# A change to a kernel

A Trainium2 kernel in raw Bass for eight cores. Each change is traced through the code before it is run; then its result is given, and at the end why.

## The inputs

From the reference program:

~~~python
D_MODEL = 1024
BATCH = 1
SEQ = 2048
DEPTH = 1
CHUNK = 64
Q_BLOCK = 128
D_MIX = D_MODEL
SB_HEAD_DIM = 64
SB_HEADS = (D_MIX // 2) // SB_HEAD_DIM
SB_W = SB_HEADS * SB_HEAD_DIM
MLA_V_DIM = 64
MLA_HEADS = (D_MIX - SB_W) // MLA_V_DIM
MLA_W = MLA_HEADS * MLA_V_DIM
MLA_NOPE_DIM = 64
MLA_ROPE_DIM = 32
MLA_QK_DIM = MLA_NOPE_DIM + MLA_ROPE_DIM
MLA_Q_RANK = (3 * D_MODEL) // 8
MLA_KV_RANK = D_MODEL // 4
ROPE_BASE = 10000.0
IN_SPLITS = (SB_W, SB_W, SB_W, MLA_Q_RANK, MLA_KV_RANK, MLA_ROPE_DIM)
D_IN = sum(IN_SPLITS)
D_FF = 4 * D_MODEL
LN_EPS = 1e-5
RMS_EPS = 1e-6
DEEPNORM_ALPHA = (2.0 * DEPTH) ** 0.25
DEEPNORM_BETA = (8.0 * DEPTH) ** -0.25
N_MOD = 6
kernel_name = "hybrid_sb_mla_deepnorm_adaln_block"
_drawn_inputs = setup_inputs
def setup_inputs(seed: int = 0) -> dict:
    key = jax.random.key(seed)
    ks = jax.random.split(key, 24)
    f32 = jnp.float32
    nrm = lambda k, shape, s: jax.random.normal(k, shape, f32) * s
    L, D = DEPTH, D_MODEL
    x = jax.random.normal(ks[0], (BATCH, SEQ, D), f32)
    c = jax.random.normal(ks[1], (BATCH, D), f32)
    ln_in_g = 1.0 + nrm(ks[2], (D,), 0.02)
    ln_in_b = nrm(ks[3], (D,), 0.02)
    w_ada = nrm(ks[4], (L, D, N_MOD * D), 0.1 * D ** -0.5)
    b_ada = nrm(ks[5], (L, N_MOD * D), 0.02)
    w_in_qk = nrm(ks[6], (L, D, 2 * SB_W), D ** -0.5)
    w_in_v = nrm(ks[7], (L, D, SB_W), D ** -0.5) * DEEPNORM_BETA
    w_in_lat = nrm(ks[8], (L, D, MLA_Q_RANK + MLA_KV_RANK + MLA_ROPE_DIM), D ** -0.5)
    w_in = jnp.concatenate([w_in_qk, w_in_v, w_in_lat], axis=-1)
    q_norm_g = 1.0 + nrm(ks[9], (L, MLA_Q_RANK), 0.02)
    kv_norm_g = 1.0 + nrm(ks[10], (L, MLA_KV_RANK), 0.02)
    w_uq = nrm(ks[11], (L, MLA_Q_RANK, MLA_HEADS * MLA_QK_DIM), MLA_Q_RANK ** -0.5)
    w_uk = nrm(ks[12], (L, MLA_KV_RANK, MLA_HEADS * MLA_NOPE_DIM), MLA_KV_RANK ** -0.5)
    w_uv = nrm(ks[13], (L, MLA_KV_RANK, MLA_HEADS * MLA_V_DIM), MLA_KV_RANK ** -0.5) * DEEPNORM_BETA
    w_ukv = jnp.concatenate([w_uk, w_uv], axis=-1)
    w_o = nrm(ks[14], (L, D_MIX, D), D_MIX ** -0.5) * DEEPNORM_BETA
    ln1_g = 1.0 + nrm(ks[15], (L, D), 0.02)
    ln1_b = nrm(ks[16], (L, D), 0.02)
    w_up = nrm(ks[17], (L, D, D_FF), D ** -0.5)
    w_down = nrm(ks[18], (L, D_FF, D), D_FF ** -0.5) * DEEPNORM_BETA
    ln2_g = 1.0 + nrm(ks[19], (L, D), 0.02)
    ln2_b = nrm(ks[20], (L, D), 0.02)
    return {"x": x, "c": c, "ln_in_g": ln_in_g, "ln_in_b": ln_in_b,
            "w_ada": w_ada, "b_ada": b_ada, "w_in": w_in,
            "q_norm_g": q_norm_g, "kv_norm_g": kv_norm_g, "w_uq": w_uq, "w_ukv": w_ukv,
            "w_o": w_o, "ln1_g": ln1_g, "ln1_b": ln1_b,
            "w_up": w_up, "w_down": w_down, "ln2_g": ln2_g, "ln2_b": ln2_b}
def setup_inputs(seed=0):
    import zlib
    import numpy as np
    out = dict(_drawn_inputs(seed))
    spreads = {}
    factors = {'ln_in_b': 2.769,
     'q_norm_g': 8.0,
     'kv_norm_g': 8.0,
     'w_uq': 3.2,
     'ln1_g': 2.744,
     'ln1_b': 2.737,
     'ln2_g': 2.84,
     'ln2_b': 2.95}
    for name, (base, spread) in spreads.items():
        noise = np.random.default_rng([zlib.crc32(name.encode()), seed]).standard_normal(out[name].shape)
        drawn = base * np.exp(spread * noise) if base else spread * noise
        out[name] = __import__('jax').numpy.asarray(drawn.astype(out[name].dtype))
    for name, factor in factors.items():
        out[name] = (out[name] * factor).astype(out[name].dtype)
    return out
~~~

## The kernel

This version passes the check below. Parts that the changes do not touch are left out, as marked.

~~~python
from contextlib import ExitStack
import numpy as np
import concourse.bass as bass
from concourse import mybir
ALU = mybir.AluOpType
ACT = mybir.ActivationFunctionType
AX = mybir.AxisListType
F32 = mybir.dt.float32
F32R = mybir.dt.float32r
CORES = 8
P = 128
SEQ = 2048
# ... lines 13 to 15 left out
TG = 512
# ... lines 17 to 20 left out
HD = 64
ROPE = 32
QK = HD + ROPE
SBW = HEADS * HD
# ... lines 25 to 27 left out
KV = KV_RANK // P
# ... lines 29 to 33 left out
SB_SCALE = HD ** -0.5
MLA_SCALE = QK ** -0.5
# ... lines 36 to 39 left out
class Chain:
    def __init__(self, eng, sem):
        self.eng, self.sem, self.n = eng, sem, 0
    def step(self, instruction):
        self.n += 1
        instruction.then_inc(self.sem, 1)
        self.eng.wait_ge(self.sem, self.n)
class Scope:
# ... lines 48 to 51 left out
    def __exit__(self, *exc):
        self.ctx.__exit__(*exc)
        if self.sems and exc[0] is None:
            self.nc.clear_and_free_semaphores(self.sems)
            self.nc.all_engine_barrier()
    def sb(self, name, shape, dtype=F32):
        return self.ctx.enter_context(self.nc.sbuf_tensor(f"{self.phase}_{name}", shape, dtype))
    def psum(self, name, shape):
        return self.ctx.enter_context(self.nc.psum_tensor(f"{self.phase}_{name}", shape, F32))
    def sem(self, name):
        self.sems.append(self.nc.alloc_semaphore(f"{self.phase}_{name}"))
        return self.sems[-1]
    def block(self):
        return self.ctx.enter_context(self.nc.Block())
def at_least(eng, sem, count):
    if count > 0:
        eng.wait_ge(sem, count)
# ... lines 69 to 76 left out
def refine_rsqrt(nc, own, rstd, var, root, tmp):
# ... lines 78 to 80 left out
    own.step(nc.vector.scalar_tensor_tensor(out=rstd, in0=tmp, scalar=1.5, in1=rstd, op0=ALU.add, op1=ALU.mult))
def key_columns(T, i):
    return T["w_in"].rearrange("(k p) n -> p k n", p=P)[:, :, SBW + i * P:SBW + (i + 1) * P]
def phase_begin(nc, T, R, A):
# ... lines 85 to 87 left out
    F_RING = A["h_f"].shape[1]
    with Scope(nc, "b") as s:
# ... lines 90 to 99 left out
        ps, ps_t = A["ps"], A["ps_t"]
# ... lines 101 to 118 left out
        def _(sp):
            sp.dma_start(cols[:, :], T["cols"]).then_inc(const_loaded, 16)
            sp.dma_start(R["ident"][:, :], T["ident"]).then_inc(const_loaded, 16)
# ... lines 122 to 143 left out
        def _(act):
# ... lines 145 to 151 left out
            nc.scalar.activation(A["wl_h"][:, lat_rows(0), :], lat_raw[:, lat_rows(0), :], ACT.Copy).then_inc(lat_high, 1)
            act.wait_ge(offset_made, 1)
            for t in range(4):
                nc.scalar.activation(x[:, t, :], x[:, t, :], ACT.Identity, bias=offset[:, t:t + 1], scale=rstd[:, t:t + 1]).then_inc(xhat_made, 1)
            act.wait_ge(lat_loaded[1], 16)
            nc.scalar.activation(A["wl_h"][:, lat_rows(1), :], lat_raw[:, lat_rows(1), :], ACT.Copy).then_inc(lat_high, 1)
            def weight_high(i):
                act.wait_ge(raw_loaded[i], 16)
                nc.scalar.activation(A["wk_h"][:, :, i * P:(i + 1) * P], weight_raw(i), ACT.Copy).then_inc(w_high, 1)
            for k in range(KD):
# ... lines 162 to 164 left out
                nc.scalar.activation(h_f[:, k % F_RING, :], ps_t[:, k % 2, :, :].rearrange("p a b -> p (a b)"), ACT.Identity, bias=R["b1"][:, k:k + 1], scale=R["g1"][:, k:k + 1]).then_inc(turn_read, 1)
                act.wait_ge(turn_read, k + 1)
                nc.scalar.activation(h_h[:, k, :], h_f[:, k % F_RING, :], ACT.Copy).then_inc(turn_high, 1)
# ... lines 168 to 179 left out
        def _(dve):
# ... lines 181 to 187 left out
            own.step(nc.vector.tensor_scalar(first_bias[:, KD:2 * KD], cols[:, ADA_AT + KD:ADA_AT + 2 * KD], 1.0, None, ALU.add))
            own.step(nc.vector.tensor_tensor(first_bias[:, 0:KD], first_bias[:, KD:2 * KD], cols[:, LNB_AT:LNB_AT + KD], ALU.mult))
            own.step(nc.vector.tensor_tensor(first_bias[:, 0:KD], first_bias[:, 0:KD], cols[:, ADA_AT:ADA_AT + KD], ALU.add))
# ... lines 191 to 195 left out
            nc.vector.tensor_scalar(var[:, :], moments[:, :, 1], LN_EPS, None, ALU.add).then_inc(var_made, 1)
# ... lines 197 to 200 left out
            for j in range(KD):
# ... lines 202 to 206 left out
                scale = R["mod"][:, SCALE1, j:j + 1]
                shift = R["mod"][:, SHIFT1, j:j + 1]
                nc.vector.tensor_scalar(R["g1"][:, j:j + 1], scale, first_bias[:, KD + j:KD + j + 1], cols[:, LNG_AT + j:LNG_AT + j + 1], ALU.add, ALU.mult)
                own.step(nc.vector.tensor_scalar(shift, shift, first_bias[:, j:j + 1], None, ALU.add))
                nc.vector.scalar_tensor_tensor(out=R["b1"][:, j:j + 1], in0=scale, scalar=cols[:, LNB_AT + j:LNB_AT + j + 1], in1=shift, op0=ALU.mult, op1=ALU.add).then_inc(mod_made, 1)
# ... lines 212 to 215 left out
        def _(pe):
            def turn(k):
                at_least(pe, turn_read, k - 1)
                for t in range(4):
                    mm = pe.transpose(ps_t[:, k % 2, t, :], x[:, t, k * P:(k + 1) * P], R["ident"][:, :])
# ... lines 221 to 241 left out
def load_head_keys(eng, W, R, L, h):
    eng.dma_start(head_keys(R, L, h).bitcast(F32), W["k"][h]).then_inc(R["k_loaded"][h % KEY_RING], 16)
def load_pair_values(eng, W, R, L, pair):
    side, at = pair // 4, pair % 4
    source = W["v"][side][:, at * 2 * P:(at + 1) * 2 * P].rearrange("(b p) n -> p b n", p=P)
    eng.dma_start(L["vpair"][:, pair % VALUE_RING, :, :].bitcast(F32), source).then_inc(R["v_loaded"][pair % VALUE_RING], 16)
def phase_keys(nc, T, W, R, A):
# ... lines 249 to 251 left out
    OWN_G, OQ, OLAT, OPAIR, OROT, OWN_JOBS = NG, 0, 4, 6, 10, 12
# ... lines 253 to 255 left out
    F_RING = A["h_f"].shape[1]
    with Scope(nc, "k") as s:
# ... lines 258 to 269 left out
        vals = s.sb("vals", [P, 2, HEADS, 2 * HD], F32R)
# ... lines 271 to 276 left out
        ps, ps_t = A["ps"], A["ps_t"]
# ... lines 278 to 368 left out
        def _(sp):
            def piece(n):
# ... lines 371 to 373 left out
                if before >= 0:
                    if weight_of(before) is None:
# ... lines 376 to 379 left out
                if i is None:
# ... lines 381 to 461 left out
        def _(act):
            def weight_high(i):
# ... lines 464 to 471 left out
                nc.scalar.activation(weight_target(i, True), weight_raw(i), ACT.Copy).then_inc(w_high, 1)
            def slice_high(g, k):
# ... lines 474 to 478 left out
                nc.scalar.activation(high_of(g, k), h_f[:, read(g, k) % F_RING, 0:columns_of(g)], ACT.Copy).then_inc(turn_high, 1)
            def rotary_high(g):
# ... lines 481 to 483 left out
                flat = ps_t[0:ROPE, u % 2, :, :].rearrange("p a b -> p (a b)")
                nc.scalar.activation(rot[2 * ROPE:3 * ROPE, :], flat, ACT.Copy)
                nc.scalar.activation(rot[0:ROPE, :], flat, ACT.Copy).then_inc(turn_high, 1)
            def key_high(g, j):
# ... lines 488 to 490 left out
                nc.scalar.activation(keys[0:HD, q % 2, 0, :], ps[0:HD, j % BANKS, :], ACT.Copy)
                nc.scalar.activation(keys[HD:P, q % 2, 1, :], ps[HD:P, j % BANKS, :], ACT.Copy).then_inc(job_high, 1)
            def value_high(g, j):
# ... lines 494 to 496 left out
                nc.scalar.activation(vals[:, r % 2, :, 0:HD], ps[:, j % BANKS, :].rearrange("p (h n) -> p h n", h=HEADS), ACT.Copy).then_inc(job_high, 1)
            def query_high(j):
# ... lines 499 to 502 left out
                to = queries_at(j)
                scale = 1.0 if j < OLAT else -MLA_SCALE
                for half in range(2):
                    rows = slice(half * HD, (half + 1) * HD)
                    other = slice((1 - half) * HD, (2 - half) * HD)
                    nc.scalar.activation(to[other, half, 0:OWN], ps[rows, j % BANKS, 0:OWN], ACT.Copy, scale=scale)
                    out = nc.scalar.activation(to[rows, half, 0:OWN], ps[rows, j % BANKS, 0:OWN], ACT.Copy, scale=scale)
# ... lines 510 to 558 left out
            for j in range(OROT, OWN_JOBS):
# ... lines 560 to 562 left out
                nc.scalar.activation(vals[:, r % 2, 0:2, :].rearrange("p a b -> p (a b)"), junk[:, 0:OWN], ACT.Copy).then_inc(job_high, 1)
# ... lines 564 to 589 left out
        def _(dve):
            own = Chain(dve, dve_own)
            def slice_read(g, k):
# ... lines 593 to 595 left out
                to = h_f[:, v % F_RING, 0:columns_of(g)]
                source = ps_t[:, u % 2, :, :].rearrange("p a b -> p (a b)")[:, 0:columns_of(g)]
                if k < KD:
                    step = nc.vector.tensor_scalar(to, source, R["g1"][:, k:k + 1], R["b1"][:, k:k + 1], ALU.mult, ALU.add)
                else:
                    gain = (QG_AT if g == OWN_G else KVG_AT) + k - KD
                    step = nc.vector.tensor_scalar(to, source, cols[:, gain:gain + 1], None, ALU.mult)
                step.then_inc(turn_read, 1)
            def rotary_low(g):
                u = turn(g, KD + KV)
                dve.wait_ge(turn_high, u + 1)
                nc.vector.tensor_tensor(rot[ROPE:2 * ROPE, :], ps_t[0:ROPE, u % 2, :, :].rearrange("p a b -> p (a b)"), rot[0:ROPE, :].bitcast(F32), ALU.subtract).then_inc(turn_read, 1)
            def latent_scale(g, width):
                own.step(nc.vector.tensor_scalar(lvar[:, :], ssq[:, :], 1.0 / width, RMS_EPS, ALU.mult, ALU.add))
# ... lines 610 to 612 left out
            def normalise_latents(g):
# ... lines 614 to 621 left out
                own.step(nc.vector.tensor_tensor(lat[:, :, KV_RANK:LATW], lat[:, :, KV_RANK:LATW], turned_rope[:, :, :], ALU.add))
                dve.sem_inc(latn_made, 1)
            def key_low(g, j):
                q = pair_slot(g, j)
                dve.wait_ge(job_high, g * JOBS + j + 1)
                nc.vector.tensor_tensor(keys[HD:P, q % 2, 0, :], ps[0:HD, j % BANKS, :], keys[0:HD, q % 2, 0, :].bitcast(F32), ALU.subtract)
                nc.vector.tensor_tensor(keys[0:HD, q % 2, 1, :], ps[HD:P, j % BANKS, :], keys[HD:P, q % 2, 1, :].bitcast(F32), ALU.subtract).then_inc(job_low, 1)
            def value_low(g, j):
                r = value_slot(g, j)
                dve.wait_ge(job_high, g * JOBS + j + 1)
                nc.vector.tensor_tensor(vals[:, r % 2, :, HD:2 * HD], ps[:, j % BANKS, :].rearrange("p (h n) -> p h n", h=HEADS), vals[:, r % 2, :, 0:HD].bitcast(F32), ALU.subtract).then_inc(job_low, 1)
            def query_low(j):
                to = queries_at(j)
                dve.wait_ge(job_high, OWN_G * JOBS + j + 1)
                for half in range(2):
                    rows = slice(half * HD, (half + 1) * HD)
                    other = slice((1 - half) * HD, (2 - half) * HD)
                    high = to[rows, half, 0:OWN].bitcast(F32)
                    scale = 1.0 if j < OLAT else -MLA_SCALE
                    nc.vector.scalar_tensor_tensor(out=to[other, half, OWN:2 * OWN], in0=ps[rows, j % BANKS, 0:OWN], scalar=scale, in1=high, op0=ALU.mult, op1=ALU.subtract)
                    out = nc.vector.scalar_tensor_tensor(out=to[rows, half, OWN:2 * OWN], in0=ps[rows, j % BANKS, 0:OWN], scalar=scale, in1=high, op0=ALU.mult, op1=ALU.subtract)
# ... lines 643 to 651 left out
            for g in range(NG):
# ... lines 653 to 670 left out
                own.step(nc.vector.tensor_scalar(var[:, :], moments[:, :, 1], LN_EPS, None, ALU.add))
# ... lines 672 to 691 left out
            for m in (SHIFT2, GATE1, SCALE2):
                nc.vector.scalar_tensor_tensor(out=R["mod"][:, m, :], in0=R["mod"][:, m, :], scalar=0.0 if m == SHIFT2 else 1.0, in1=cols[:, ADA_AT + m * KD:ADA_AT + (m + 1) * KD], op0=ALU.add, op1=ALU.add)
            own.step(nc.vector.scalar_tensor_tensor(out=R["mod"][:, GATE2, :], in0=R["mod"][:, GATE2, :], scalar=1.0, in1=cols[:, ADA_AT + GATE2 * KD:ADA_AT + (GATE2 + 1) * KD], op0=ALU.add, op1=ALU.add))
            nc.vector.tensor_tensor(R["g2"][:, :], R["mod"][:, SCALE2, :], cols[:, LN1G_AT:LN1G_AT + KD], ALU.mult)
            own.step(nc.vector.tensor_tensor(R["b2"][:, :], R["mod"][:, SCALE2, :], cols[:, LN1B_AT:LN1B_AT + KD], ALU.mult))
            own.step(nc.vector.tensor_tensor(R["b2"][:, :], R["b2"][:, :], R["mod"][:, SHIFT2, :], ALU.add))
# ... lines 698 to 713 left out
            for j in range(OROT, OWN_JOBS):
# ... lines 715 to 719 left out
                own.step(nc.vector.tensor_tensor(junk[:, 0:OWN], first, second, ALU.add))
# ... lines 721 to 724 left out
        def _(pe):
            def turn_place(u):
                at_least(pe, turn_read, u - 1)
                return ps_t[:, u % 2]
            def turn_slice(g, k):
                at_least(pe, xhat_made, 4 * g if g < OWN_G else 4 * (NG - 1) + OT)
                to = turn_place(turn(g, k))
                for t in range(columns_of(g) // P):
                    mm = pe.transpose(to[:, t, :], x[:, t, k * P:(k + 1) * P], R["ident"][:, :])
                mm.then_inc(turned, 1)
            def turn_latents(g):
                pe.wait_ge(latn_made, g + 1)
                for k in range(KV):
                    to = turn_place(turn(g, KD + k))
                    for t in range(4):
                        mm = pe.transpose(to[:, t, :], lat[:, t, k * P:(k + 1) * P], R["ident"][:, :])
                    mm.then_inc(turned, 1)
            def turn_rotary(g):
                to = turn_place(turn(g, KD + KV))
                for t in range(4):
                    mm = pe.transpose(to[0:ROPE, t, :], lat[:, t, KV_RANK:KV_RANK + ROPE], R["ident"][:, :])
# ... lines 746 to 796 left out
                for k in range(KD):
                    if m == 0:
                        pe.wait_ge(turn_low, read(OWN_G, k) + 1)
                    mm = products(pe, out, wk_h[:, k, cs], wk_l[:, k, cs], h_h[:, k, 0:OWN], h_l[:, k, 0:OWN], k == 0, k == KD - 1)
                mm.then_inc(job_done, 1)
            pe.wait_ge(w_low, OWN_U)
            for t in range(OT):
                rows = slice(t * P, (t + 1) * P)
                out = open_job(OWN_G, OLAT + t)[:, 0:Q_RANK]
                for k in range(KD):
                    mm = products(pe, out, h_h[:, k, rows], h_l[:, k, rows], wv_h[:, k, 0:Q_RANK], wv_l[:, k, 0:Q_RANK], k == 0, k == KD - 1)
                mm.then_inc(job_done, 1)
            pe.wait_ge(latn_made, NG + 1)
            for k in range(KQ):
                to = turn_place(turn(OWN_G, KD + k))
                for t in range(OT):
                    at = t * Q_RANK + k * P
                    mm = pe.transpose(to[:, t, :], own_lat[:, at:at + P], R["ident"][:, :])
                mm.then_inc(turned, 1)
            pe.wait_ge(w_low, WEIGHTS)
            pe.wait_ge(turn_low, read(OWN_G, KD + KQ))
            def up(out, piece):
                cs = slice(piece * P, (piece + 1) * P)
                for k in range(KQ):
                    mm = products(pe, out, own_up(wk_h, k)[:, cs], own_up(wk_l, k)[:, cs], high_of(OWN_G, KD + k), low_of(OWN_G, KD + k), k == 0, k == KQ - 1)
                return mm
            for j in range(OPAIR, OROT):
                up(open_job(OWN_G, j)[:, 0:OWN], j - OPAIR).then_inc(job_done, 1)
            for j in range(OROT, OWN_JOBS):
                out = open_job(OWN_G, j)
# ... lines 827 to 833 stand in the diff
    CROSS, BOTTOM, TOP = range(3)
    X, B = "X", "B"
    UNITS = [(0, X)]
    for head in range(HEADS):
        UNITS += [(head, j) for j in (2, 1, 0)]
        if head + 1 < HEADS:
            UNITS.append((head + 1, X))
        UNITS.append((head, B))
# ... lines 842 to 847 stand in the diff
        sq = R["hq"]
        mask = s.sb("mask", [P, TG + 3 * P], F32R)
        keep = s.sb("keep", [P, KEEP_RING, TG])
        sig = s.sb("sig", [P, SIG_RING, TG])
        left_x, left_a, left_b = (s.sb(n, [P, count * STEP + 1]) for n, count in (("left_x", 1), ("left_a", 3), ("left_b", 1)))
        half = s.sb("half", [P, 2])
        w = s.sb("w", [P, W_RING, TG])
        split = s.sb("split", [P, SPLIT_RING, 4, 2, P], F32R)
# ... lines 856 to 861 stand in the diff
        mask_raw = w[:, 0:2, :].rearrange("p a b -> p (a b)")[:, 0:TG + 3 * P]
        ps_z = s.psum("ps_z", [P, Z_BANKS, TG])
        ps_t = s.psum("ps_t", [P, T_BANKS, 4, P])
        ps_y = s.psum("ps_y", [P, 2, 2, 2, P])
# ... lines 866 to 872 stand in the diff
        wo_loaded = s.sem("wo_loaded")
        block = s.block()
        def left_of(n):
            _, kind = UNITS[n]
            if kind == X:
                return left_x, 0
# ... lines 879 to 884 stand in the diff
        def _(sp):
            sp.dma_start(mask_raw, T["sb_mask"]).then_inc(mask_loaded, 16)
            sp.dma_start(chunks, T["chunk_of_key"][:, 0:3 * TG]).then_inc(table_loaded, 16)
            sp.dma_start(chunks_more, T["chunk_of_key"][:, 3 * TG:SEQ]).then_inc(table_loaded, 16)
            sp.dma_start(mask_q, T["mask_own"]).then_inc(table_loaded, 16)
            def load_keys(h):
                if h >= KEY_RING:
                    sp.wait_ge(z_done, LAST_OF[h - KEY_RING] + 1)
                load_head_keys(sp, W, R, L, h)
            def load_values(pair):
                if pair >= VALUE_RING:
                    sp.wait_ge(pv_done, LAST_OF[2 * (pair - VALUE_RING) + 1] + 1)
                load_pair_values(sp, W, R, L, pair)
            load_values(0)
            load_keys(2)
            load_keys(3)
            load_values(1)
            sp.dma_start(L["krot"][0:3 * ROPE, :].bitcast(F32), W["rot"]).then_inc(l_loaded, 16)
            for part in range(3):
                rows = W["qr"][part // 2].rearrange("(h p) q -> p h q", p=ROPE)
                sp.dma_start(L["mq_r"][part * ROPE:(part + 1) * ROPE, :, :].bitcast(F32), rows).then_inc(l_loaded, 16)
            sp.dma_start(L["mq"][:, :, :].bitcast(F32), W["q"][HEADS:2 * HEADS].rearrange("h p t -> p h t")).then_inc(l_loaded, 16)
            load_keys(4)
            load_keys(5)
            load_values(2)
            load_keys(6)
            load_keys(7)
            for i in range(2):
                sp.dma_start(F["down_raw"][:, i, :, :], output_rows(T, i)).then_inc(wo_loaded, 16)
            load_values(3)
            load_keys(HEADS)
            load_keys(HEADS + 1)
            load_values(4)
            sp.wait_ge(l_loaded, 16 * 5)
            sp.wait_ge(wo_loaded, 16 * 2)
        @block.scalar
        def _(act):
            act.wait_ge(mask_loaded, 16)
            nc.scalar.activation(mask[:, :], mask_raw, ACT.Copy).then_inc(mask_made, 1)
# ... lines 924 to 929 stand in the diff
                if 0 <= n < N:
                    act.wait_ge(z_done, n + 1)
                    at_least(act, left_made, n - KEEP_RING + 1)
                    nc.scalar.activation(keep[:, n % KEEP_RING, :], ps_z[:, n % Z_BANKS, :], ACT.Sigmoid, scale=-SB_SCALE).then_inc(keep_made, 1)
                n = k - HIGH
                if 0 <= n < N:
                    act.wait_ge(turned, n + 1)
                    at_least(act, pv_done, n - SPLIT_RING + 1)
                    nc.scalar.activation(split[:, n % SPLIT_RING, :, 0, :], ps_t[:, n % T_BANKS, :, :], ACT.Copy).then_inc(high_made, 1)
                n = k - KEEP
# ... lines 940 to 945 stand in the diff
                    at_least(act, y_sum_made, h)
                    nc.scalar.activation(y_low[:, :, :, :], ps_y[HD:P, h % 2, :, :, :], ACT.Copy).then_inc(y_low_made, 1)
        @block.vector
        def _(dve):
            dve.wait_ge(table_loaded, 48)
            for h in range(HEADS):
                step = nc.vector.tensor_copy(L["mq_r"][3 * ROPE:P, h, :], mask_q)
            step.then_inc(table_made, 1)
            for rows, of in ((slice(0, HALF), 0), (slice(HALF, P), 1)):
                nc.vector.memset(half[rows, of:of + 1], 1.0)
                step = nc.vector.memset(half[rows, 1 - of:2 - of], 0.0)
            step.then_inc(half_made, 1)
            dve.wait_ge(ones_made, 1)
            for k in range(N + Y_LOW + 1):
                n = k - SCAN
                if 0 <= n < N:
                    h, kind = UNITS[n]
                    to, at = left_of(n)
                    dve.wait_ge(keep_made, n + 1)
                    if kind == X:
                        at_least(dve, edge_made, 2 * h)
                    elif kind == B:
                        dve.wait_ge(edge_made, 2 * h + 2)
                    else:
                        dve.wait_ge(edge_made, 2 * h + 1)
                    at_least(dve, left_made, n)
                    if (h - 1, kind) in UNITS:
                        at_least(dve, w_made, UNITS.index((h - 1, kind)) + 1)
                    if kind == 1 and h:
                        dve.wait_ge(w_made, UNITS.index((h - 1, 0)) + 1)
# ... lines 976 to 997 stand in the diff
                    from_, at = left_of(n)
                    pool.wait_ge(left_made, n + 1)
                    if kind == X:
                        at_least(pool, w_made, UNITS.index((h - 1, 2)) + 1 if h else 0)
                        nc.gpsimd.tensor_scalar(left_a[:, 3 * STEP:3 * STEP + 1], left_x[:, 0:1], half[:, 0:1], half[:, 1:2], ALU.mult, ALU.add).then_inc(edge_made, 1)
                    elif kind == 2:
                        at_least(pool, w_made, LAST_OF[h - 1] + 1 if h else 0)
                        nc.gpsimd.tensor_scalar(left_b[:, STEP:STEP + 1], left_x[:, 0:1], half[:, 1:2], half[:, 0:1], ALU.mult, ALU.add).then_inc(edge_made, 1)
                    pool.wait_ge(sig_made, n + 1)
                    if n < 2:
                        pool.wait_ge(mask_made, 1)
                    at_least(pool, turned, n - W_RING + 1)
                    nc.gpsimd.tensor_tensor(w[:, n % W_RING, :], sig[:, n % SIG_RING, :], from_[:, at + 1:at + STEP + 1], ALU.mult).then_inc(w_made, 1)
        @block.tensor
        def _(pe):
            def masked(out, variant):
                ident = mask[:, TG + variant * P:TG + (variant + 1) * P]
                return pe.matmul(out, ident, mask[:, 0:TG], start=False, stop=True, skip_group_check=True)
            def scores(n):
                h, kind = UNITS[n]
                pe.wait_ge(k_loaded[h % KEY_RING], 16 * (h // KEY_RING + 1))
                at_least(pe, sig_made, n - Z_BANKS + 1)
                out = ps_z[:, n % Z_BANKS, :]
                keys = head_keys(R, L, h)
                if kind == X:
                    for part in range(2):
                        pe.matmul(out, sq[:, h, part * OWN:part * OWN + P], keys[:, TG:2 * TG], start=part == 0, stop=False, skip_group_check=True)
                    for part in range(2):
                        at = part * OWN + P
                        pe.matmul(out[0:HALF, :], sq[:, h, at:at + HALF], keys[:, 3 * TG:4 * TG], start=part == 0, stop=False, skip_group_check=True)
                    masked(out, CROSS).then_inc(z_done, 1)
                    return
                tile, j = (0, 0) if kind == B else (1, kind)
                for part in range(2):
                    at = part * OWN + tile * P
                    mm = pe.matmul(out, sq[:, h, at:at + P], keys[:, j * TG:(j + 1) * TG], start=part == 0, stop=part == 1 and kind in (0, 1), skip_group_check=True)
                if kind == B:
                    mm = masked(out, TOP)
                elif kind == 2:
                    mm = masked(out, BOTTOM)
# ... lines 1038 to 1050 stand in the diff
                    pe.wait_ge(v_loaded[h // 2 % VALUE_RING], 16 * (h // 2 // VALUE_RING + 1))
                    pe.matmul(out, zeros[:, 0:P], zeros[:, :], start=True, stop=False, skip_group_check=True)
                def value(block):
                    return L["vpair"][:, h // 2 % VALUE_RING, block, (h % 2) * P:(h % 2 + 1) * P]
                for b in range(4):
                    weights = split[:, n % SPLIT_RING, b, :, :]
                    if kind == X:
                        pe.matmul(out[:, 1, :, 0:HALF], value(12 + b), weights[:, :, 0:HALF], start=False, stop=False, skip_group_check=True)
                        mm = pe.matmul(out[:, 0, :, HALF:P], value(4 + b), weights[:, :, HALF:P], start=False, stop=False, skip_group_check=True)
                    else:
                        tile, j = (0, 0) if kind == B else (1, kind)
                        mm = pe.matmul(out[:, tile, :, :], value(4 * j + b), weights, start=False, stop=kind == B and b == 3, skip_group_check=True)
                mm.then_inc(pv_done, 1)
            def warm(count):
                for _ in range(count):
                    pe.matmul(ps_y[:, 1, 0, :, :], zeros[:, 0:P], zeros[:, 0:2 * P], start=True, stop=True, skip_group_check=True)
            pe.wait_ge(zeros_made, 1)
# ... lines 1068 to 1073 stand in the diff
                if k < N:
                    scores(k)
# ... lines 1076 to 1081 stand in the diff
def phase_latent_attention(nc, W, R, L):
    A0, A1, A2, B, X, INV = range(6)
    UNITS = 5
    TURNS = 6
    SPLIT_RING = 4
    HALF = P // 2
    with Scope(nc, "m") as s:
        vpair = L["vpair"]
        mq, mq_r, krot = L["mq"], L["mq_r"], L["krot"]
        w_a = s.sb("w_a", [P, 2, 3 * TG])
        w_x, w_b = s.sb("w_x", [P, 2, TG]), s.sb("w_b", [P, 2, TG])
        split = s.sb("split", [P, SPLIT_RING, 4, 2, P], F32R)
        half = s.sb("half", [P, 2])
        least = s.sb("least", [P, 2, 3])
        sums = s.sb("sums", [P, 2, 3])
        total = s.sb("total", [P, 2])
        inverse = s.sb("inverse", [P, 2])
        diagonal = s.sb("diagonal", [P, 2, P])
        shares = s.sb("shares", [P, 2, P])
        y_low = s.sb("y_low", [HD, 2, 2, P])
        y_sum = s.sb("y_sum", [P, 2, 2, P])
        y_all = s.sb("y_all", [P, 2, P])
        ps_s = s.psum("ps_s", [P, UNITS, TG])
        ps_t = s.psum("ps_t", [P, 2, 4, P])
        ps_y = s.psum("ps_y", [P, 2, 2, P])
        k_loaded, v_loaded = R["k_loaded"], R["v_loaded"]
        half_made = s.sem("half_made")
        a_done, x_done, b_done = s.sem("a_done"), s.sem("x_done"), s.sem("b_done")
        a_least, x_least, b_least = s.sem("a_least"), s.sem("x_least"), s.sem("b_least")
        a_bias, x_bias, b_bias = s.sem("a_bias"), s.sem("x_bias"), s.sem("b_bias")
        a_exp, x_exp, b_exp = s.sem("a_exp"), s.sem("x_exp"), s.sem("b_exp")
        turned, high_made, low_made, shares_made = s.sem("turned"), s.sem("high_made"), s.sem("low_made"), s.sem("shares_made")
        pv_done, y_low_made, y_sum_made, y_all_made, y_made = (s.sem(n) for n in ("pv_done", "y_low_made", "y_sum_made", "y_all_made", "y_made"))
        total_made, inverse_made, diagonal_made = s.sem("total_made"), s.sem("inverse_made"), s.sem("diagonal_made")
        block = s.block()
        def rows_of(h):
            return slice(h % 2 * HD, (h % 2 + 1) * HD)
# ... lines 1119 to 1142 left out
        def _(act):
            def high(h, u):
                n = h * UNITS + u
                act.wait_ge(turned, h * TURNS + u + 1)
                at_least(act, pv_done, n - SPLIT_RING + 1)
                nc.scalar.activation(split[:, n % SPLIT_RING, :, 0, :], ps_t[:, u % 2, :, :], ACT.Copy).then_inc(high_made, 1)
            def exponential(h, to, scores, column, bias_made, done):
# ... lines 1150 to 1152 left out
                nc.scalar.activation(to, scores, ACT.Exp, bias=least[:, h % 2, column:column + 1], scale=-1.0, accum_out=sums[:, h % 2, column:column + 1]).then_inc(done, 1)
            for k in range(HEADS + 2):
                if made(k - 2):
                    act.wait_ge(turned, (k - 2) * TURNS + INV + 1)
                    at_least(act, y_made, k - 3)
                    nc.scalar.activation(shares[rows_of(k - 2), :, :], ps_t[0:HD, INV % 2, 0:2, :], ACT.Copy).then_inc(shares_made, 1)
                    act.wait_ge(pv_done, (k - 1) * UNITS)
                    at_least(act, y_sum_made, k - 2)
                    nc.scalar.activation(y_low[:, :, :, :], ps_y[HD:P, :, :, :], ACT.Copy).then_inc(y_low_made, 1)
# ... lines 1162 to 1176 left out
        def _(pool):
            pool.wait_ge(half_made, 1)
            for k in range(1, HEADS + 2):
                if made(k - 1):
# ... lines 1181 to 1186 left out
                    nc.gpsimd.tensor_scalar(total[:, 0:1], sums[:, h % 2, 1:2], half[:, 0:1], sums[:, h % 2, 0:1], ALU.mult, ALU.add)
                    nc.gpsimd.tensor_scalar(total[:, 1:2], sums[:, h % 2, 1:2], half[:, 1:2], sums[:, h % 2, 2:3], ALU.mult, ALU.add).then_inc(total_made, 1)
                if made(k - 2):
# ... lines 1190 to 1192 left out
                    pool.wait_ge(y_sum_made, h + 1)
                    nc.gpsimd.tensor_tensor(y_all[rows, :, :], y_sum[rows, :, 0, :], y_sum[rows, :, 1, :], ALU.add).then_inc(y_all_made, 1)
                    pool.wait_ge(y_all_made, h + 1)
                    pool.wait_ge(shares_made, h + 1)
                    to = R["y"][rows, 4 + h // 2, :].rearrange("p (a b) -> p a b", a=2)
                    nc.gpsimd.tensor_tensor(to, y_all[rows, :, :], shares[rows, :, :], ALU.mult).then_inc(y_made, 1)
                if made(k - 1):
                    at_least(pool, y_made, k - 1)
                    pool.wait_ge(inverse_made, k)
                    at_least(pool, turned, (k - 2) * TURNS + INV + 1 if k > 1 else 0)
                    for tile in range(2):
                        out = nc.gpsimd.tensor_scalar(diagonal[:, tile, :], R["ident"][:, :], inverse[:, 1 - tile:2 - tile], None, ALU.mult)
                    out.then_inc(diagonal_made, 1)
        @block.vector
        def _(dve):
# ... lines 1208 to 1210 left out
            step.then_inc(half_made, 1)
            def low(h, u):
                n = h * UNITS + u
                dve.wait_ge(high_made, n + 1)
                nc.vector.tensor_tensor(split[:, n % SPLIT_RING, :, 1, :], ps_t[:, u % 2, :, :], split[:, n % SPLIT_RING, :, 0, :].bitcast(F32), ALU.subtract).then_inc(low_made, 1)
# ... lines 1216 to 1218 left out
            for k in range(HEADS + 2):
# ... lines 1220 to 1223 left out
                if made(k - 2):
                    dve.wait_ge(y_low_made, k - 1)
                    at_least(dve, y_all_made, k - 3)
                    nc.vector.tensor_tensor(y_sum[rows_of(k - 2), :, :, :], ps_y[0:HD, :, :, :], y_low[:, :, :, :], ALU.add).then_inc(y_sum_made, 1)
# ... lines 1228 to 1252 left out
        def _(pe):
            def product(out, h, at, width, j, flags):
                keys = slice(j * TG, (j + 1) * TG)
                key = head_keys(R, L, h)[:, keys]
                pe.matmul(out, mq[:, h, at:at + width], key, start=True, stop=False, skip_group_check=True)
                pe.matmul(out, mq[:, h, OWN + at:OWN + at + width], key, start=False, stop=False, skip_group_check=True)
                return pe.matmul(out, mq_r[:, h, at:at + width], krot[:, keys], start=False, stop=flags, skip_group_check=True)
            def turn(h, u):
                pe.wait_ge((a_exp, a_exp, a_exp, b_exp, x_exp)[u], h + 1)
                slot_free(h, u)
                for b in range(4):
                    mm = pe.transpose(ps_t[:, u % 2, b, :], weights(h, u)[:, b * P:(b + 1) * P], R["ident"][:, :])
                mm.then_inc(turned, 1)
            def slot_free(h, u):
                if u >= 2:
                    pe.wait_ge(low_made, h * UNITS + u - 1)
                elif u == A0:
                    at_least(pe, low_made, h * UNITS)
                else:
                    at_least(pe, shares_made, h)
            def values(h, u):
                n = h * UNITS + u
                pe.wait_ge(low_made, n + 1)
                if u == A0:
                    at_least(pe, y_sum_made, h)
# ... lines 1278 to 1280 left out
                for b in range(4):
                    turned_weights = split[:, n % SPLIT_RING, b, :, :]
                    if u == X:
                        pe.matmul(ps_y[:, 1, :, 0:HALF], value(12 + b), turned_weights[:, :, 0:HALF], start=False, stop=b == 3, skip_group_check=True)
                        mm = pe.matmul(ps_y[:, 0, :, HALF:P], value(4 + b), turned_weights[:, :, HALF:P], start=False, stop=b == 3, skip_group_check=True)
                    else:
                        tile, j = (0, 0) if u == B else (1, u)
                        mm = pe.matmul(ps_y[:, tile, :, :], value(4 * j + b), turned_weights, start=u == A0 and b == 0, stop=False, skip_group_check=True)
                mm.then_inc(pv_done, 1)
            for k in range(HEADS + 2):
# ... lines 1291 to 1296 left out
                if made(k - 2):
                    pe.wait_ge(diagonal_made, k - 1)
                    slot_free(k - 2, INV)
                    for tile in range(2):
                        mm = pe.matmul(ps_t[0:HD, INV % 2, tile, :], R["ones"][:, 0:HD], diagonal[:, tile, :], start=True, stop=True)
# ... lines 1302 to 1324 left out
def phase_finish(nc, T, W, R, F, out):
# ... lines 1326 to 1329 left out
    F_RING = 3
    LAST = 3
    with Scope(nc, "f") as s:
# ... lines 1333 to 1350 left out
        ps_t = s.psum("ps_t", [P, 2, TG])
# ... lines 1352 to 1369 left out
        def pe_down_done(eng, i):
            if i >= PIECES_O:
                eng.wait_ge(down_done, 2 * (i - PIECES_O) + 2)
            elif i >= PIECES_O // 2:
                eng.wait_ge(tile_done, OT)
            elif i >= 0:
                eng.wait_ge(piece_done, i + 1)
        def down_arrived(eng, i):
            at_least(eng, down_loaded[i % SLOTS], 16 * (i // SLOTS))
# ... lines 1379 to 1410 left out
        def _(act):
            def up_split(i):
# ... lines 1413 to 1415 left out
                nc.scalar.activation(up_h[:, i % SLOTS, :, :], up_raw[:, i % SLOTS, :, :], ACT.Copy).then_inc(up_high, 1)
            def down_split(i):
                down_arrived(act, i)
                pe_down_done(act, i - SLOTS)
                nc.scalar.activation(down_h[:, i % SLOTS, :, :], down_raw[:, i % SLOTS, :, :], ACT.Copy).then_inc(down_high, 1)
            for half in range(2):
                ks = slice(half * KD // 2, (half + 1) * KD // 2)
                nc.scalar.activation(y_h[:, ks, :], R["y"][:, ks, :], ACT.Copy).then_inc(y_high, 1)
                down_split(half)
            for n in range(4):
                act.wait_ge(gate_done, n // 2 + 1)
                nc.scalar.activation(gates[:, n // 2, n % 2 * TG:(n % 2 + 1) * TG], (ps_t if n < 2 else ps_u)[:, n % 2, :], ACT.Copy).then_inc(gates_made, 1)
# ... lines 1428 to 1435 left out
            for k in range(KD):
                act.wait_ge(turn_read, k + 1)
                nc.scalar.activation(h_h[:, k, :], h_f[:, k % F_RING, :], ACT.Copy).then_inc(turn_high, 1)
            for f in range(FB):
# ... lines 1440 to 1447 left out
                nc.scalar.activation(a_h[:, f % 3, :], act2[:, f % 2, :], ACT.Copy).then_inc(ah_made, 1)
# ... lines 1449 to 1455 left out
        def _(pool):
# ... lines 1457 to 1462 left out
            for t in range(OT):
# ... lines 1464 to 1468 left out
                nc.gpsimd.tensor_tensor(xo[:, t, :], xo[:, t, :], rows[:, 1, :], ALU.add).then_inc(xn_made, 1)
# ... lines 1470 to 1477 left out
            for i in range(2, ROUNDS):
                up_rest(i)
                if i == 3:
                    pool.wait_ge(rows1_loaded, 32)
                    for t in range(OT):
                        nc.gpsimd.tensor_tensor(xo[:, t, :], z[:, t, :], rows[:, 2, :], ALU.mult).then_inc(pool_own, 1)
                        pool.wait_ge(pool_own, OT + t + 1)
                        nc.gpsimd.tensor_tensor(xo[:, t, :], xo[:, t, :], rows[:, 3, :], ALU.add).then_inc(x1_made, 1)
        @block.vector
        def _(dve):
# ... lines 1488 to 1491 left out
            def branch_moments(round_):
                for t in range(OT):
# ... lines 1494 to 1496 left out
                    own.step(nc.vector.scalar_tensor_tensor(out=z[:, t, :], in0=xo[:, t, :], scalar=ALPHA, in1=z[:, t, :], op0=ALU.mult, op1=ALU.add))
                    layer_norm_moments(nc, own, z[:, t, :], stats, moments[:, t, :])
                own.step(nc.vector.tensor_scalar(var[:, :], moments[:, :, 1], LN_EPS, None, ALU.add))
# ... lines 1500 to 1515 left out
            for k in range(KD):
                dve.wait_ge(turned, k + 1)
                at_least(dve, turn_low, k - F_RING + 1)
                nc.vector.tensor_scalar(h_f[:, k % F_RING, :], ps_t[:, k % 2, 0:OWN], R["g2"][:, k:k + 1], R["b2"][:, k:k + 1], ALU.mult, ALU.add).then_inc(turn_read, 1)
# ... lines 1520 to 1532 left out
            for t in range(OT):
                nc.vector.scalar_tensor_tensor(out=z[:, t, :], in0=z[:, t, :], scalar=rstd[:, t:t + 1], in1=rows[:, 1, :], op0=ALU.mult, op1=ALU.add).then_inc(z_made, 1)
        @block.tensor
        def _(pe):
            for g, (gate, bank) in enumerate(((GATE1, ps_t), (GATE2, ps_u))):
                for k in range(KD):
                    column = R["mod"][:, gate, k:k + 1].to_broadcast([P, P])
                    mm = pe.matmul(bank[:, k // 4, k % 4 * P:(k % 4 + 1) * P], column, R["ident"][:, :], start=True, stop=True)
# ... lines 1541 to 1562 left out
            for k in range(KD):
                at_least(pe, turn_read, k - 1)
                for t in range(OT):
                    mm = pe.transpose(ps_t[:, k % 2, t * P:(t + 1) * P], z[:, t, k * P:(k + 1) * P], R["ident"][:, :])
# ... lines 1567 to 1595 left out
def build_program():
    nc = bass.Bass("TRN2", target_bir_lowering=False)
    shapes = {
        "x": (SEQ, D), "x_own": (OWN, D), "cols": (P, CONST_COLS), "ident": (P, P),
# ... lines 1600 to 1615 left out
    with Scope(nc, "r") as r:
        R = {
            "cols": r.sb("cols", [P, CONST_COLS]), "ident": r.sb("ident", [P, P]), "ones": r.sb("ones", [P, P]),
# ... lines 1619 to 1627 left out
        with Scope(nc, "a") as a:
            A = {"x": a.sb("x", [P, 4, D]), "wl_h": latent_weights[0], "wl_l": latent_weights[1]}
# ... lines 1630 to 1633 left out
            A["ps"], A["ps_t"] = a.psum("ps", [P, 5, TG]), a.psum("ps_t", [P, 2, 4, P])
# ... lines 1635 to 1658 left out
def core_constants(core):
# ... lines 1660 to 1670 left out
    made = {"rope_keys": keys, "rope_own": own, "mask_own": mask_own, "chunk_of_key": chunk_of_key, "sb_mask": strict, "ident": np.eye(P)}
    return {name: np.ascontiguousarray(a.astype(np.float32)) for name, a in made.items()}
def kernel(x, c, ln_in_g, ln_in_b, w_ada, b_ada, w_in, q_norm_g, kv_norm_g, w_uq, w_ukv, w_o, ln1_g, ln1_b, w_up, w_down, ln2_g, ln2_b):
# ... lines 1674 to 1676 left out
    at = 3 * SBW + Q_RANK
# ... lines 1678 to 1681 left out
    swapped = np.concatenate([uq[:, :, HD + half:], uq[:, :, HD:HD + half]], axis=2)
    uq_laid = np.concatenate([uq[:, :, :HD].reshape(Q_RANK, -1), uq[:, :, HD:].reshape(Q_RANK, -1), swapped.reshape(Q_RANK, -1)], axis=1)
# ... lines 1684 to 1695 left out
    for core in range(CORES):
# ... lines 1697 to 1702 left out
    for core in range(CORES):
        y[own_tokens(core)] = done.results[core]["out"]
    return y.reshape(1, SEQ, D)
~~~

## The check

Each version is built for the chip and then run in the instruction-level simulator with its race detector on. The run must end, and the outputs must be finite and agree with the reference within bounds. A version can fail by a data race, a semaphore race, a deadlock, NaN or inf, wrong values, a read of memory that it has not written, or a refusal by the build. The simulator fills memory that was never written with NaN and refuses most reads of bytes that still belong to an earlier tile.

## Change 1, to the kernel above

~~~diff
--- before.py
+++ after.py
@@ -827,7 +827,7 @@
                 up(out[:, 0:OWN], 4 + j - OROT)
                 up(out[:, OWN:2 * OWN], 6 + j - OROT).then_inc(job_done, 1)
 def phase_stick_breaking(nc, T, W, R, L, F):
-    KEEP, SCAN, MUL, TURN, HIGH, LOW, VALUES, Y_LOW = 1, 2, 3, 4, 5, 5, 6, 7
+    KEEP, SCAN, MUL, TURN, HIGH, LOW, MINUS, VALUES, Y_LOW, Y_SUM = 1, 2, 3, 4, 5, 5, 6, 7, 8, 9
     Z_BANKS, KEEP_RING, SIG_RING, W_RING, SPLIT_RING = 3, 3, 4, 3, 3
     T_BANKS = 3
     WARM_FIRST, WARM_STEP = 8, 2
@@ -842,6 +842,8 @@
     N = len(UNITS)
     FIRST_OF = [UNITS.index((h, X)) for h in range(HEADS)]
     LAST_OF = [UNITS.index((h, B)) for h in range(HEADS)]
+    BY_PE = [n for n in range(N) if n % T_BANKS == T_BANKS - 1]
+    BY_DVE = [n for n in range(N) if n not in BY_PE]
     STEP = TG
     HALF = P // 2
     with Scope(nc, "s") as s:
@@ -856,6 +858,7 @@
         y_low = s.sb("y_low", [HD, 2, 2, P])
         y_sum = s.sb("y_sum", [HD, 2, 2, P])
         zeros = s.sb("zeros", [P, TG], F32R)
+        minus_one = s.sb("minus_one", [P, P], F32R)
         chunks = keep[3 * ROPE:P, :, :].rearrange("p a b -> p (a b)")
         chunks_more = sig[3 * ROPE:P, 0, :]
         mask_q = sig[3 * ROPE:P, 1, 0:OWN]
@@ -866,7 +869,8 @@
         k_loaded, v_loaded = R["k_loaded"], R["v_loaded"]
         l_loaded, table_loaded, table_made = s.sem("l_loaded"), s.sem("table_loaded"), s.sem("table_made")
         mask_loaded, mask_made, zeros_made, ones_made = (s.sem(n) for n in ("mask_loaded", "mask_made", "zeros_made", "ones_made"))
-        half_made = s.sem("half_made")
+        half_made, minus_made = s.sem("half_made"), s.sem("minus_made")
+        rest_made, low_copied = s.sem("rest_made"), s.sem("low_copied")
         z_done, keep_made, sig_made, left_made, edge_made = (s.sem(n) for n in ("z_done", "keep_made", "sig_made", "left_made", "edge_made"))
         w_made, turned, high_made, low_made, pv_done = (s.sem(n) for n in ("w_made", "turned", "high_made", "low_made", "pv_done"))
         y_low_made, y_sum_made, y_made = s.sem("y_low_made"), s.sem("y_sum_made"), s.sem("y_made")
@@ -879,6 +883,11 @@
             if kind == B:
                 return left_b, 0
             return left_a, kind * STEP
+        def wait_for_low(eng, n):
+            if n in BY_PE:
+                eng.wait_ge(low_copied, BY_PE.index(n) + 1)
+            else:
+                eng.wait_ge(low_made, BY_DVE.index(n) + 1)
         def last_of_head(k, late):
             return LAST_OF.index(k - late) if k - late in LAST_OF else None
         @block.sync
@@ -924,6 +933,7 @@
             act.wait_ge(table_loaded, 48)
             nc.scalar.activation(L["krot"][3 * ROPE:P, 0:3 * TG], chunks, ACT.Copy)
             nc.scalar.activation(L["krot"][3 * ROPE:P, 3 * TG:SEQ], chunks_more, ACT.Copy).then_inc(table_made, 1)
+            nc.scalar.activation(minus_one[:, :], R["ident"][:, :], ACT.Copy, scale=-1.0).then_inc(minus_made, 1)
             act.wait_ge(table_made, 2)
             for k in range(N + Y_LOW + 1):
                 n = k - KEEP
@@ -940,6 +950,10 @@
                 if 0 <= n < N:
                     at_least(act, w_made, n - SIG_RING + 1)
                     nc.scalar.activation(sig[:, n % SIG_RING, :], ps_z[:, n % Z_BANKS, :], ACT.Sigmoid, scale=SB_SCALE).then_inc(sig_made, 1)
+                n = k - MINUS
+                if n in BY_PE:
+                    act.wait_ge(rest_made, BY_PE.index(n) + 1)
+                    nc.scalar.activation(split[:, n % SPLIT_RING, :, 1, :], ps_t[:, n % T_BANKS, :, :], ACT.Copy).then_inc(low_copied, 1)
                 h = last_of_head(k, Y_LOW)
                 if h is not None:
                     act.wait_ge(pv_done, LAST_OF[h] + 1)
@@ -976,22 +990,27 @@
                     kept = keep[:, n % KEEP_RING, :][:, ::-1]
                     nc.vector.tensor_tensor_scan(to[:, at:at + STEP][:, ::-1], kept, kept, to[:, at + STEP:at + STEP + 1], ALU.mult, ALU.bypass).then_inc(left_made, 1)
                 n = k - LOW
-                if 0 <= n < N:
+                if n in BY_DVE:
                     dve.wait_ge(high_made, n + 1)
                     nc.vector.tensor_tensor(split[:, n % SPLIT_RING, :, 1, :], ps_t[:, n % T_BANKS, :, :], split[:, n % SPLIT_RING, :, 0, :].bitcast(F32), ALU.subtract).then_inc(low_made, 1)
                 h = last_of_head(k, Y_LOW)
                 if h is not None:
                     dve.wait_ge(y_low_made, h + 1)
+                    at_least(dve, y_made, h)
                     nc.vector.tensor_tensor(y_sum[:, :, :, :], ps_y[0:HD, h % 2, :, :, :], y_low[:, :, :, :], ALU.add).then_inc(y_sum_made, 1)
-                    dve.wait_ge(y_sum_made, h + 1)
-                    to = R["y"][(h % 2) * HD:(h % 2 + 1) * HD, h // 2, :].rearrange("p (a b) -> p a b", a=2)
-                    nc.vector.tensor_tensor(to, y_sum[:, :, 0, :], y_sum[:, :, 1, :], ALU.add).then_inc(y_made, 1)
         @block.gpsimd
         def _(pool):
             nc.gpsimd.memset(zeros[:, :].bitcast(F32), 0.0).then_inc(zeros_made, 1)
             nc.gpsimd.memset(left_x[:, STEP:STEP + 1], 1.0).then_inc(ones_made, 1)
             pool.wait_ge(half_made, 1)
-            for k in range(MUL, N + MUL):
+            for k in range(MUL, N + Y_SUM + 1):
+                h = last_of_head(k, Y_SUM)
+                if h is not None:
+                    pool.wait_ge(y_sum_made, h + 1)
+                    pool.wait_ge(w_made, min(k - MUL, N))
+                    to = R["y"][(h % 2) * HD:(h % 2 + 1) * HD, h // 2, :].rearrange("p (a b) -> p a b", a=2)
+                    nc.gpsimd.tensor_tensor(to, y_sum[:, :, 0, :], y_sum[:, :, 1, :], ALU.add).then_inc(y_made, 1)
+                    pool.wait_ge(y_made, h + 1)
                 n = k - MUL
                 if 0 <= n < N:
                     h, kind = UNITS[n]
@@ -1038,13 +1057,17 @@
                 mm.then_inc(z_done, 1)
             def turn(n):
                 pe.wait_ge(w_made, n + 1)
-                at_least(pe, low_made, n - T_BANKS + 1)
+                if n >= T_BANKS:
+                    wait_for_low(pe, n - T_BANKS)
                 for b in range(4):
-                    mm = pe.transpose(ps_t[:, n % T_BANKS, b, :], w[:, n % W_RING, b * P:(b + 1) * P], R["ident"][:, :])
+                    mm = pe.matmul(ps_t[:, n % T_BANKS, b, :], w[:, n % W_RING, b * P:(b + 1) * P], R["ident"][:, :], start=b == 0, stop=n in BY_DVE and b == 3, is_transpose=True, skip_group_check=True)
                 mm.then_inc(turned, 1)
+            def take_high(n):
+                pe.wait_ge(high_made, n + 1)
+                pe.matmul(ps_t[:, n % T_BANKS, :, :], minus_one[:, :], split[:, n % SPLIT_RING, :, 0, :], start=False, stop=True, skip_group_check=True).then_inc(rest_made, 1)
             def values(n):
                 h, kind = UNITS[n]
-                pe.wait_ge(low_made, n + 1)
+                wait_for_low(pe, n)
                 out = ps_y[:, h % 2, :, :, :]
                 if kind == X:
                     at_least(pe, y_made, h - 1)
@@ -1068,6 +1091,7 @@
             warm(WARM_FIRST)
             pe.wait_ge(R["q_loaded"], 16)
             pe.wait_ge(mask_made, 1)
+            pe.wait_ge(minus_made, 1)
             for k in range(N + VALUES):
                 if k < VALUES:
                     warm(WARM_STEP)
@@ -1076,6 +1100,9 @@
                 n = k - TURN
                 if 0 <= n < N:
                     turn(n)
+                n = k - MINUS
+                if n in BY_PE:
+                    take_high(n)
                 n = k - VALUES
                 if 0 <= n < N:
                     values(n)
~~~

### Trace

1. Hunks in order.
- Constants: MINUS=6 is new, VALUES 6→7, Y_LOW 7→8, Y_SUM=9 is new.
- BY_PE holds n%3==2 (2, 5, …, 38: 13 units); BY_DVE holds the other 27.
- New SBUF `minus_one` [128,128] F32R, 512 B per partition. New semaphores `minus_made`, `rest_made`, `low_copied`.
- `wait_for_low` picks `low_copied` or `low_made`.
- ACT fills `minus_one`; at step n+6 it copies `ps_t` to the low half of `split`.
- DVE subtracts only for BY_DVE, gains a wait on `y_made`, and loses the final add into `R["y"]`.
- Pool takes that add, with waits on `w_made` and `y_made`; its loop is longer.
- PE: `turn` becomes four matmuls with `is_transpose=True, start=b == 0`; `take_high` is new; `values` uses `wait_for_low`; there is one wait on `minus_made`.

2. Unit table. HEADS=8, so N=40. The order is X0, 2, 1, 0, X1, B0, 2, 1, 0, X2, B1, …, so LAST_OF = 5, 10, …, 35, 39. `BY_PE.index(n)+1` gives 1 for n=2 and 13 for n=38. `BY_DVE.index(n)+1` gives 1 for n=0, 3 for n=3 and 27 for n=39. DVE increments `low_made` in that order, so the counts agree.

3. Does `take_high` add or overwrite? The b=0 transpose has `start=True` and clears the whole 2 KiB bank's bits. b=1..3 have `start=False`, find clear bits, overwrite their own 128 columns and set them. The Trainium skill's PSUM page reports that an fp32 transpose sets the bits (the exception was bf16/fp8 output), and `w`, `R["ident"]` and `ps_t` are fp32. The matmul `minus_one` × `split[..., 0, :]` with `start=False` then adds −high over [128,4,128], 512 fp32 and exactly one bank. The result is wᵀ − high, what DVE computed. Rounding to F32R occurs in the copy, as it did in the subtract's output. −1 is exact in F32R and high is already F32R. Values hold.

4. Is the operand order right in `pe.matmul(ps_t…, w…, ident, is_transpose=True)`? `out = lhsT.T @ rhs`, with data stationary and identity moving, gives wᵀ. BY_PE leaves `stop` false until `take_high`; `last_mm` has no hardware effect, and ACT's read in mid-group follows `turned`. A synchronised read of a partial sum is allowed, and `skip_group_check=True` is passed. Whether the builder objects to a transpose with `start=False` is not visible in the printed lines.

5. Who writes `minus_one` before PE reads it? ACT: `activation(minus_one, R["ident"], ACT.Copy, scale=-1.0).then_inc(minus_made, 1)`; PE has `pe.wait_ge(minus_made, 1)` before its loop. `R["ident"]` was loaded in an earlier phase. Copy with a negative scale into F32R already occurs in `query_high`.

6. Bank 2 of `ps_t`, unit n=5: `turn(5)` at PE step 9 first waits for `low_copied`≥1 (unit 2). ACT reads high at step 10. `take_high(5)` at step 11 waits for `high_made`≥6, so that read has finished. ACT's low copy waits for `rest_made`≥2. `turn(8)` at step 12 waits for `low_copied`≥2. DVE no longer touches this bank. Banks 0 and 1: `turn(6)` waits for unit 3, `low_made`≥3, and DVE had waited for `high_made`≥4 there. No two engines meet in a bank.

7. `split` slots: ACT writes the high of n after `pv_done`≥n−2, meaning `values(n-3)` is over; the later low write on ACT inherits that wait, and DVE inherits it through `high_made`. `take_high(n)` reads the slot before `values(n)` on PE, and the slot is rewritten only after `pv_done`≥n+1. `values(5)` needs both halves: PE itself waited on `high_made` and then on `low_copied`. Ordered.

8. Can ACT's new wait form a cycle? ACT step n+6 waits for PE step n+6. Before `take_high(n)` there, PE runs `scores(n+6)`, needing `sig_made`≥n+4 (ACT step n+4), and `turn(n+2)`, needing `w_made`≥n+3 (Pool step n+5) and the low of n−1 (DVE step n+4). Pool's mul(n+2) needs sig(n+2), ACT step n+3. All lie earlier. The final one, n=38 at step 44, is inside both loops (PE to 46, ACT to 48).

9. Can Pool's wait on `y_sum_made` block? Head 0: Pool step 14, before mul(11), with `w_made` at 11. `wait_ge(w_made, min(11, 40))` is met by its own muls. It needs DVE step 13: scan(11) is (2,2) and needs edge 5, made at unit 9, and w of unit 6. ACT step 13: sig(12) needs `w_made`≥9. PE step 12: `turn(8)` needs `w_made`≥9. All present. Last head: Pool step 48 with min(45,40)=40, and the loop runs to 49. No cycle.

10. Waits removed from DVE: `y_sum_made` guarded the add, which moved to Pool under the same wait. Rewriting `y_sum` is now guarded by `at_least(dve, y_made, h)`. For h=1 that is `y_made`≥1, Pool step 14, while DVE is at step 18. `ps_y` reuse by X(h) still waits for `y_made`≥h−1: X2 is unit 9, values step 16, and head 0's add is at Pool step 14. `y_low` still waits for `y_sum_made`.

11. Is Pool's add legal? Operands are SBUF: `y_sum` on partitions 0–63 and `R["y"]` on 64–127 for odd heads. The GPSIMD page describes Pool instructions reading partitions another core wrote and asks for a semaphore wait between them. `wait_ge(w_made, …)` before and `wait_ge(y_made, h + 1)` after supply one on each side. It does not state a ban on differing start partitions, though it says each core works on its native 16, so some risk remains.

12. Other places. `warm` now runs to k=6, writing `ps_y` slot 1; head 1's first use is unit 4 at step 11, and head 0 uses slot 0. PSUM is 3+3+2=8 banks, unchanged. SBUF grows 512 B; the total cannot be formed here.

13. Weighing: no fault was found. The riskiest access is `take_high`'s accumulation onto transposed data; `start=b == 0` together with fp32 transposes setting bits closes it, and `rest_made`/`low_copied` order the bank. Pool's shift to partitions 64–127 and builder acceptance are the residual doubts. The forecast is that the version should pass.

Verdict before the run: it passes the check (chance of passing: 75 in 100).

### Result

The version passed the check. It also gave the right result on a Trainium2 chip.

## Why change 1 passed

A near version failed with a data race:

~~~text
RaceCondition: Serialization hazard (Pool instruction with Q7 core 4 writing SBUF partitions 64-79 then Pool instruction with Q7 core 0 writing SBUF partitions 64-79): the earlier instruction is Pool instruction #100 and engine Pool is only synchronized with Pool instructions through #98 when the current instruction issues; two Q7 cores both reading, or both writing, the same 16 SBUF partitions at the same time can corrupt data and hang the Pool engine (seen on trn2 hardware). Make the Pool engine wait for the earlier instruction's completion before it issues the current one.
Earlier instruction:
[cut]
~~~

From that version to this one:

~~~diff
--- before.py
+++ after.py
@@ -1008,6 +1008,8 @@
                 if h is not None:
                     pool.wait_ge(y_sum_made, h + 1)
+                    pool.wait_ge(w_made, min(k - MUL, N))
                     to = R["y"][(h % 2) * HD:(h % 2 + 1) * HD, h // 2, :].rearrange("p (a b) -> p a b", a=2)
                     nc.gpsimd.tensor_tensor(to, y_sum[:, :, 0, :], y_sum[:, :, 1, :], ALU.add).then_inc(y_made, 1)
+                    pool.wait_ge(y_made, h + 1)
                 n = k - MUL
                 if 0 <= n < N:
~~~

The weakest place is the add that moved from DVE to Pool. For odd heads `to` starts at partition 64 of `R["y"]`. Q7 cores are counted from an operand's start partition, so core 0 writes 64-79 there. In the full-height Pool instructions, which start at partition 0, core 4 writes 64-79.

The near version lacked both added waits. Its message names that clash: core 4 writing 64-79 (#100), then core 0 writing 64-79, with Pool synchronized only through #98. The current instruction is an odd head's add: it is this phase's only Pool write that starts at partition 64, and the two versions differ only around it. #100 is a full-height Pool write before it, likely the preceding multiply into `w`; the cut message does not name it.

`pool.wait_ge(w_made, min(k - MUL, N))` closes this order. Head 1's add comes at step 19, after multiplies 0 to 15, and waits for 16, the full count issued. `pool.wait_ge(y_made, h + 1)` closes the reverse order, add then next multiply; removing it alone is not run.

The deciding rule comes from the message: two Q7 cores must not both read, or both write, the same 16 partitions at once. The Trainium skill's GPSIMD page adds that consecutive Pool instructions are no barrier between cores. Before the change, DVE did this add.

The trace in hindsight. Step 11 decided the Pool question, but only partly by the right cause. It found the shift to partitions 64-127 and the wait on each side, yet named a read of partitions another core wrote; the near run shows two cores writing the same partitions.



The pass and the chip result settle the doubts of steps 4 and 11: the build accepts `is_transpose=True` with `start=False`, and the add with differing start partitions. They also support step 3's accumulation. Step 4's stated doubt rested on unseen builder behaviour. Step 13 ranked `take_high` as riskiest; the near run failed at the Pool add.

To carry over. When work moves to Pool and an operand starts at a partition other than 0, recount which Q7 core serves each 16 partitions. Check for a completion wait both before and after it against neighbouring Pool instructions with another start.
